# A change to a kernel

A Trainium2 kernel in Tile. Each change is traced through the code before it is run; then its result is given, and at the end why.

## The inputs

From the reference program:

~~~python
D_MODEL = 1024
BATCH = 1
SEQ = 512
DEPTH = 2
D_FF = 2816
NORM_EPS = 1e-6
FFN_RES_WEIGHT = 0.5
D_CONV = D_MODEL
CONV_WIDTH = 31
CONV_LN_EPS = 1e-5
MLA_HEADS = 8
Q_LORA = 512
KV_LORA = 256
QK_NOPE = 128
QK_ROPE = 64
V_HEAD = 128
ROPE_THETA = 10000.0
Q_BLOCK = 128
IN_COLS = 2 * D_CONV + Q_LORA + KV_LORA + QK_ROPE
OUT_COLS = D_CONV + MLA_HEADS * V_HEAD
RWKV_HEAD = 64
RWKV_HEADS = D_MODEL // RWKV_HEAD
DECAY_LORA = 64
AAA_LORA = 64
GATE_LORA = 128
RWKV_GN_EPS = 64e-5
N_SHIFT_MIX = 6
kernel_name = 'hybrid_conv_mla_rwkv7_macaron'
~~~

The reference program's inputs, by name, type and shape:

~~~text
x: float32 [1, 512, 1024]
positions: int32 [1, 512]
ffn_norm: float32 [2, 2, 1024]
ffn_w_gate: float32 [2, 2, 1024, 2816]
ffn_w_up: float32 [2, 2, 1024, 2816]
ffn_w_down: float32 [2, 2, 2816, 1024]
mix_norm_even: float32 [1, 1024]
w_in: float32 [1, 1024, 2880]
conv_w: float32 [1, 31, 1024]
conv_b: float32 [1, 1024]
conv_ln_g: float32 [1, 1024]
conv_ln_b: float32 [1, 1024]
q_norm: float32 [1, 512]
w_uq: float32 [1, 512, 1536]
kv_norm: float32 [1, 256]
w_ukv: float32 [1, 256, 2048]
w_out: float32 [1, 2048, 1024]
mix_norm_odd: float32 [1, 1024]
time_mu: float32 [1, 6, 1024]
w_r: float32 [1, 1024, 1024]
w_k: float32 [1, 1024, 1024]
w_v: float32 [1, 1024, 1024]
w_o: float32 [1, 1024, 1024]
w0: float32 [1, 1024]
w1: float32 [1, 1024, 64]
w2: float32 [1, 64, 1024]
a0: float32 [1, 1024]
a1: float32 [1, 1024, 64]
a2: float32 [1, 64, 1024]
g1: float32 [1, 1024, 128]
g2: float32 [1, 128, 1024]
k_k: float32 [1, 1024]
k_a: float32 [1, 1024]
r_k: float32 [1, 16, 64]
ln_x_g: float32 [1, 1024]
ln_x_b: float32 [1, 1024]
final_norm: float32 [1024]
~~~

## The kernel

This version passes the check below. Parts that the changes do not touch are left out, as marked.

~~~python
from contextlib import ExitStack, contextmanager
from itertools import zip_longest
import numpy as np
import concourse.bass as bass
import concourse.tile as tile
from concourse import mybir
from concourse.masks import make_identity
F32 = mybir.dt.float32
F32R = mybir.dt.float32r
I32 = mybir.dt.int32
AF = mybir.ActivationFunctionType
ALU = mybir.AluOpType
AX = mybir.AxisListType
P = 128
T = 512
D = 1024
KD = D // P
DFF = 2816
NJ = DFF // P
NORM_EPS = 1e-6
C = 64
NC = T // C
RAW, UNIT = 8, 4
DVE_CONV = 2
AHEAD = 3
# ... lines 26 to 33 stand in the diff
class Weights:
    def __init__(self, k, src, nblocks, name):
        self.k, self.src, self.n, self.name = k, src, nblocks, name
        self.q = self.loaded = 0
        self.raws, self.raw, self.hi, self.lo = [], None, None, None
    def load(self):
# ... lines 40 to 43 left out
        self.raws.append(raw)
        self.loaded += m
    def next(self, n=1):
        k, nc, q = self.k, self.k.nc, self.q
        if q % RAW == 0:
            if self.loaded == q:
                self.load()
            self.raw = self.raws.pop(0)
        if q % UNIT == 0:
            m = min(UNIT, self.n - q)
            part = self.raw[:, (q % RAW) * P : (q % RAW + m) * P]
            self.hi = k.wpool.tile([P, UNIT * P], F32R, tag="whi", name=f"{self.name}h{q}", bufs=k.nsplit)
            self.lo = k.wpool.tile([P, UNIT * P], F32R, tag="wlo", name=f"{self.name}l{q}", bufs=k.nsplit)
            nc.scalar.copy(out=self.hi[:, : m * P], in_=part)
            nc.vector.tensor_sub(self.lo[:, : m * P], part, self.hi[:, : m * P].bitcast(F32))
        self.q += n
        s = slice((q % UNIT) * P, (q % UNIT + n) * P)
        return self.hi[:, s], self.lo[:, s]
class Trunk:
    def __init__(self, tc, ctx, vecs):
        self.tc, self.nc = tc, tc.nc
        nc = self.nc
        self.cpool = ctx.enter_context(tc.tile_pool(name="consts", bufs=1))
        self.dram = ctx.enter_context(tc.tile_pool(name="scratch", bufs=1, space=bass.MemoryType.DRAM))
        self.vecs, self.vec = vecs, {}
        self.load_vectors(self.cpool, "norms")
        self.ident = self.cpool.tile([P, P], F32, name="ident")
        make_identity(nc, self.ident)
        self.ones = self.cpool.tile([P, P], F32, name="ones")
        nc.gpsimd.memset(self.ones, 1.0)
        self.mhalf = self.cpool.tile([P, 8], F32, name="mhalf")
        nc.scalar.activation(out=self.mhalf, in_=self.ones[:, 0:8], func=AF.Copy, scale=-0.5)
        self.rest_mu = self.cpool.tile([P, 6 * KD], F32, name="rest_mu")
        nc.vector.tensor_scalar(out=self.rest_mu, in0=self.col("time_mu", 0, 6 * KD), scalar1=-1.0, scalar2=1.0, op0=ALU.mult, op1=ALU.add)
        self.x = [self.cpool.tile([P, T], F32, name=f"x{f}") for f in range(KD)]
        self.n = 0
        self.nraw, self.nsplit = 3, 4
        self.wpool = ctx.enter_context(tc.tile_pool(name="weights", bufs=1))
        self.xpool = ctx.enter_context(tc.tile_pool(name="operands", bufs=1))
    @contextmanager
    def phase(self, name, bufs, banks):
        self.bufs = bufs
        with self.tc.tile_pool(name=name, bufs=1, reuse_waits="tile") as self.apool:
            with self.psum_banks(name, banks):
                yield
    @contextmanager
    def psum_banks(self, name, banks):
        self.banks = banks
        with self.tc.tile_pool(name=name + "_ps", bufs=1, space=bass.MemoryType.PSUM, reuse_waits="tile") as self.ps:
            yield
    def tile(self, name, tag="t", dt=F32, n=T):
        self.n += 1
        if tag == "xs":
            return self.xpool.tile([P, n], dt, tag=tag, name=f"{name}_{self.n}", bufs=16)
        return self.apool.tile([P, n], dt, tag=tag, name=f"{name}_{self.n}", bufs=self.bufs[tag])
    def small(self, name, n=4, dt=F32):
        self.n += 1
        return self.apool.tile([P, n], dt, tag=f"s{n}", name=f"{name}_{self.n}", bufs=self.bufs.get(f"s{n}", 8))
    def psum(self, name, tag="ps"):
        self.n += 1
        return self.ps.tile([P, T], F32, tag=tag, name=f"{name}_{self.n}", bufs=self.banks[tag])
    def col(self, name, k=0, n=1):
        part, c, _ = COLS[name]
# ... lines 107 to 118 left out
    def split(self, src, name, tag):
        hi, lo = self.tile(name + "h", tag, F32R), self.tile(name + "l", tag, F32R)
        self.nc.scalar.copy(out=hi, in_=src)
        self.nc.vector.tensor_sub(lo, src, hi.bitcast(F32))
        return hi, lo
    def sum_squares(self, tiles, tag="t"):
        nc = self.nc
        sqs = []
        for x in tiles:
            sq = self.tile("sq", tag)
            nc.scalar.activation(out=sq, in_=x, func=AF.Square)
            if len(sqs) == 2:
                nc.vector.tensor_add(sqs[0], sqs[0], sqs.pop())
            sqs.append(sq)
        return sqs
    def token_mean(self, addends, count, tag="pt", eps=0.0):
        nc = self.nc
        ps = self.psum("tf", tag)
# ... lines 137 to 147 left out
    def spread_psum(self, r, tag="t", bank="pt"):
# ... lines 149 to 152 left out
        ps = self.psum("bc", bank)
        nc.tensor.matmul(ps, lhsT=self.ones, rhs=dg, start=True, stop=True)
        return ps
    def await_norm(self, gain, last=False):
        self.n += 1
        self.gain, self.last, self.xs = gain, last, []
        self.squares = [self.cpool.tile([P, T], F32, tag="r", name=f"r{self.n}", bufs=2)]
    def finished(self, f):
# ... lines 161 to 163 left out
        if self.last:
            self.xs.append(self.tile("xg", "xs"))
        else:
            self.xs.append((self.tile("xh", "xs", F32R), self.tile("xl", "xs", F32R)))
            hi, lo = self.xs[-1]
            nc.scalar.activation(out=hi, in_=self.x[f], func=AF.Copy, scale=g)
            nc.vector.scalar_tensor_tensor(out=lo, in0=self.x[f], scalar=g, in1=hi.bitcast(F32), op0=ALU.mult, op1=ALU.subtract)
# ... lines 171 to 194 left out
    def dense_group(self, n, w, xs, tag="ps"):
        out = [self.psum("grp", tag) for _ in range(n)]
        for k, x in enumerate(xs):
            for ps in out:
                self.product(ps, w.next(), x, k == 0, k == len(xs) - 1)
        return out
    def ffn_body(self, name, gu, w_down, coming, out):
        nc = self.nc
        xs = self.xs
        dn = Weights(self, w_down, NJ * KD, name + "dn")
        first = self.dense_group(2 * FIRST, gu, xs)
        r, _ = self.norm()
# ... lines 207 to 222 left out
        for f in range(KD):
# ... lines 224 to 229 left out
            if self.last and f == 5:
                half = self.turned(0)
# ... lines 232 to 255 left out
        nc.scalar.copy(out=sw[0:64, :], in_=src[64:128, :])
        nc.scalar.copy(out=sw[64:128, :], in_=src[0:64, :])
# ... lines 258 to 304 left out
        nc.scalar.copy(out=out.rearrange("p (f u) -> p f u", f=2), in_=a.rearrange("p (u f) -> p f u", f=2))
        return out
    def conv_taps(self, c):
        nc = self.nc
        n, row = T // 2, T // 2 + 3
        ps, e = self.psum("cv", "pt"), self.tile("ce", "p")
        out = self.tile("cv", "cv")
        for half in range(2):
# ... lines 313 to 318 left out
            xs = []
# ... lines 320 to 332 left out
    def mixer_body(self, w_in, w_uq, w_uk, w_uv, w_out_attn, w_out_conv, coming):
        nc = self.nc
        scale = (128 + 64) ** -0.5
        xs = self.xs
# ... lines 337 to 340 left out
        def gated(c):
            ps = []
            for tag in ("ps", "sc"):
                ps.append(first.pop(0) if first else self.psum("cag", tag))
                if c > 1 or c == 1 and tag == "sc":
                    self.dense(ps[-1], w, xs)
            t = self.tile("gl")
            nc.vector.tensor_mul(t, ps[1], r)
            nc.scalar.activation(out=t, in_=t, func=AF.Tanh, scale=0.5)
            nc.vector.scalar_tensor_tensor(out=t, in0=t, scalar=1.0, in1=r, op0=ALU.add, op1=ALU.mult)
            return ps[0], t
        hc = []
        for c in range(DVE_CONV):
            pa, t = gated(c)
            hc.append(self.tile("hc", "cy"))
            nc.vector.scalar_tensor_tensor(out=hc[c], in0=pa, scalar=0.5, in1=t, op0=ALU.mult, op1=ALU.mult)
        for i in range(6):
            ps = self.psum("lat")
            self.dense(ps, w, xs)
            z.append(self.tile("z", "cv"))
            nc.scalar.copy(out=z[i], in_=ps)
        ps = self.psum("kpe")
        self.dense(ps, w, xs)
# ... lines 364 to 367 left out
        for par in range(2):
            kpe.append(self.tile("kpe", "a"))
# ... lines 370 to 372 left out
        for c in range(DVE_CONV, KD):
            self.shifted(c, *gated(c))
            if c > DVE_CONV:
                cs.append(self.conv_taps(c - 1))
        cs.append(self.conv_taps(KD - 1))
        conv = self.conv_out([self.conv_direct(c, hc[c]) for c in range(DVE_CONV)] + cs, w_out_conv)
        next(conv)
        wv = Weights(self, w_uv, 16, "wuv")
        v = [[None] * 2 for _ in range(4)]
        for g in range(2):
            wb = [wv.next(4) for _ in range(2)]
            for b in range(4):
                ps = self.psum("v")
# ... lines 386 to 392 left out
                nc.scalar.copy(out=v[b][g], in_=ps)
        wq, wk = Weights(self, w_uq, 12 * 4, "wuq"), Weights(self, w_uk, 16, "wuk")
        def queries(h):
            nonlocal qpe
            if h % 2 == 0:
                ps = self.psum("qpe")
# ... lines 399 to 401 left out
            psq, psk = self.psum("qn"), self.psum("kn")
            self.dense(psq, wq, xq)
            self.dense(psk, wk, xkv)
            qn, kn = self.tile("qn", "xs"), self.tile("kn", "xs")
            nc.scalar.copy(out=qn, in_=psq)
            nc.scalar.copy(out=kn, in_=psk)
            return qn, kn, qpe
        def scores(h, qn, kn, qpe):
            out = []
            for i in range(4):
                n, q = (i + 1) * P, slice(i * P, (i + 1) * P)
                ps = self.psum("sc", "sc")
# ... lines 414 to 417 left out
                nc.vector.tensor_tensor_reduce(out=p[:, :n], in0=ps[:, :n], in1=self.mask[:, T - n :], scale=-scale,
# ... lines 419 to 422 left out
                out.append(p)
            return out
        def values(h, probs):
            po = self.psum("o")
            for i, p in enumerate(probs):
                n, q = (i + 1) * P, slice(i * P, (i + 1) * P)
                pt = self.psum("pt", "pt")
                for b in range(i + 1):
                    nc.tensor.transpose(pt[:, b * P : (b + 1) * P], p[:, b * P : (b + 1) * P], self.ident)
                pT = self.tile("pT")
                nc.scalar.copy(out=pT[:, :n], in_=pt[:, :n])
                for b in range(i + 1):
                    nc.tensor.matmul(po[:, q], lhsT=v[b][h // 4][:, (h % 4) * P : (h % 4 + 1) * P],
                                     rhs=pT[:, b * P : (b + 1) * P], start=(b == 0), stop=(b == i))
            return self.split(po, "o", "xs")
        qpe, os = None, []
        qk = {h: queries(h) for h in range(AHEAD)}
        probs = scores(0, *qk.pop(0))
        for h in range(8):
            if h + AHEAD < 8:
                qk[h + AHEAD] = queries(h + AHEAD)
            after = scores(h + 1, *qk.pop(h + 1)) if h < 7 else None
            os.append(values(h, probs))
            probs = after
            for _ in range(CONV_STEPS.count(h)):
                next(conv)
        for _ in conv:
# ... lines 450 to 452 left out
        self.close(wo, os, MIX_GROUPS, "ps")
    def close(self, w, xs, groups, tag, old=None):
        f = 0
        for n in groups:
            for ps in self.dense_group(n, w, xs, tag):
                self.nc.vector.tensor_add(self.x[f], (old or self.x)[f], ps)
                self.finished(f)
                f += 1
    def conv_out(self, cs, w_out):
# ... lines 462 to 470 left out
        ys = []
        for c, a in enumerate(cs):
            nc.vector.scalar_tensor_tensor(out=a, in0=a, scalar=self.col("conv_ln_g", c), in1=rs, op0=ALU.mult, op1=ALU.mult)
            y, hi, lo = self.tile("cy", "hp", n=T + 6)[:, :T], self.tile("cyh", "cv", F32R), self.tile("cyl", "cy", F32R)
            nc.scalar.activation(out=y.rearrange("p (u f) -> p f u", f=2), in_=a.rearrange("p (f u) -> p f u", f=2), func=AF.Silu,
                                 bias=self.col("conv_ln_b", c))
            nc.vector.tensor_copy(hi, y)
            nc.vector.tensor_sub(lo, y, hi.bitcast(F32))
            ys.append((hi, lo))
        yield
        wo = Weights(self, w_out, KD * KD, "woc")
        for f in range(KD):
            ps = self.psum("wo", "wo")
            self.dense(ps, wo, ys)
            nc.vector.tensor_add(self.x[f], self.x[f], ps)
            yield
    def time_mix(self, src, coming):
        bufs = {"t": 13, "s": 6, "mx": 2, "q": 4, "so0": 2, "so1": 2, "m": 3}
        with self.phase("rwkv", bufs, {"ps": 2, "xy": 4, "pt": 2}):
            self.load_vectors(self.apool, "rwkv")
            self.time_mix_body(src, coming)
    def keep(self, name, dt=F32, n=T):
# ... lines 493 to 499 stand in the diff
            return out
        self.half_w0 = derived("half_w0", self.col("w0", 0, KD), 0.5, 0.0)
        self.half_a0 = derived("half_a0", self.col("a0", 0, KD), 0.5, 0.0)
        self.half_ka = derived("half_ka", self.col("k_a", 0, KD), 0.5, 0.0)
        self.rest_ka = derived("rest_ka", self.col("k_a", 0, KD), -0.5, 1.0)
        self.neg_kk = derived("neg_kk", self.col("k_k", 0, KD), -1.0, 0.0)
        self.resets = self.apool.tile([P, T], F32, tag="resets", name="resets", bufs=1)
# ... lines 507 to 510 left out
        self.pc = self.keep("pc", n=KD * NC).rearrange("p (f c) -> p f c", f=KD)
        self.kbd = self.dram.tile([NC, 2, P, 4, 2, C], F32, name="kbd")
        self.ard = self.dram.tile([NC // 2, 4, P, 2, 2, 2 * C], F32, name="ard")
        self.ebd, self.ud = (self.dram.tile([NC // 2, 2, P, 4, 2 * C], F32, name=n) for n in ("ebd", "ud"))
        self.ld = [self.dram.tile([C, 2, 4, NC, C], F32, name=f"ld{g}") for g in range(2)]
        self.td = [self.dram.tile([P, 32, 32], F32, name=f"td{g}") for g in range(2)]
        self.tnd = [self.dram.tile([64, 32, 32], F32, name=f"tnd{g}") for g in range(2)]
        spill = self.dram.tile([KD, P, T], F32, name="spill")
        for k in range(KD):
            self.nc.sync.dma_start(out=spill[k], in_=self.x[k])
        hid, hg = self.lora_hidden(src["w_lora1"])
        xn = self.x
        w = {n: Weights(self, src[n], m, n) for n, m in
             (("w_r", 64), ("w_k", 64), ("w_v", 64), ("w_o", 64), ("w_g2", 8))}
        high = self.tc.high_priority
        self.yall = self.keep("ys", n=KD * T).rearrange("p (f t) -> p f t", f=KD)
# ... lines 527 to 533 stand in the diff
        nc.vector.tensor_sub(wa[1], raw, wa[0].bitcast(F32))
        vectors = []
        for f in range(KD):
            nc.scalar.copy(out=self.ys[f], in_=next(k))
            with high():
# ... lines 539 to 595 stand in the diff
        self.product(ps, w.next(), hg, True, True)
        if f % 2 == 0:
# ... lines 598 to 604 stand in the diff
            for k in range(KD):
                if len(xs) <= k:
# ... lines 607 to 613 stand in the diff
        nc = self.nc
        hi, lo = (self.tile(n, "xs", F32R) for n in ("xmh", "xml"))
        t = self.tile("mx", "mx")
        nc.scalar.activation(out=t, in_=xn[k], func=AF.Copy, scale=self.rest_mu[:, c : c + 1])
        nc.vector.scalar_tensor_tensor(out=t[:, 1:], in0=xn[k][:, : T - 1], scalar=self.col("time_mu", c), in1=t[:, 1:],
                                       op0=ALU.mult, op1=ALU.add)
        nc.scalar.copy(out=hi, in_=t)
        nc.vector.tensor_sub(lo, t, hi.bitcast(F32))
        return hi, lo
    def decays(self, f, w, hid):
        nc = self.nc
        pw, pa = self.psum("w", "xy"), self.psum("a", "xy")
        for n, (wp, hp) in enumerate(((0, 0), (0, 1), (1, 0))):
            for ps, q in zip((pw, pa), ROWS):
                nc.tensor.matmul(ps, lhsT=w[wp][q], rhs=hid[hp][q], start=n == 0, stop=n == 2)
        k = self.ys[f]
        s, a, gate, nkk = (self.tile(n) for n in ("s", "a", "gate", "nkk"))
# ... lines 631 to 635 left out
        nc.scalar.activation(out=gate, in_=a, func=AF.Identity, scale=self.half_ka[:, f : f + 1], bias=self.rest_ka[:, f : f + 1])
        nc.vector.tensor_mul(k, k, gate)
        nc.scalar.activation(out=gate, in_=nkk, func=AF.Square)
        n = self.small("nk", 8)
        nc.vector.tensor_scalar_max(n, self.head_sums(gate), 1e-24)
        nc.gpsimd.tensor_tensor(out=n, in0=n, in1=self.mhalf, op=ALU.pow)
        return s, a, gate, nkk, n
    def chunk_vectors(self, f, c, a, e, nkk, n):
        nc = self.nc
        g, i = f // 4, f % 4
        pd, be = self.pb[:, f, :T], self.pb[:, f, T:]
        nc.scalar.activation(out=pd, in_=c, func=AF.Exp, scale=-DECAY)
        nc.scalar.activation(out=c, in_=c, func=AF.Exp, scale=DECAY)
        nc.gpsimd.tensor_copy(self.pc[:, f, :], pd[:, C - 1 :: C])
        nc.scalar.copy(out=e.rearrange("p (h v) -> p h v", v=64), in_=n.unsqueeze(2).to_broadcast([P, 8, 64]))
        inv = self.psum("sp", "pt")
        for b in range(4):
            nc.tensor.transpose(inv[:, b * P : (b + 1) * P], e[:, b * P : (b + 1) * P], self.ident)
        nc.vector.tensor_mul(nkk, nkk, inv)
        nc.vector.scalar_tensor_tensor(out=a, in0=a, scalar=1.0, in1=nkk, op0=ALU.add, op1=ALU.mult)
        nc.vector.scalar_tensor_tensor(out=be, in0=a, scalar=-0.5, in1=c, op0=ALU.mult, op1=ALU.mult)
        al, pv = (t.rearrange("p (c t) -> p c t", c=NC) for t in (nkk, pd))
        nc.vector.tensor_mul(al[:, :, 1:], al[:, :, 1:], pv[:, :, : C - 1])
        nc.vector.tensor_mul(c, c, self.ys[f])
        self.by_chunk(self.ard[:, f // 2, :, f % 2, 0], nkk)
        for j in range(2):
            r = ROWS[j]
            self.by_chunk(self.kbd[:, g, r, i, j], c[r])
            self.by_chunk(self.kbd[:, g, r, i, 1 - j], be[r])
        nc.scalar.copy(out=a, in_=self.chunk_products(be, nkk))
        for j in range(2):
            self.nc.sync.dma_start(out=self.ld[g][:, j, i], in_=a[ROWS[1 - j]].rearrange("p (c t) -> p c t", c=NC))
    def receptance(self, f, pr, ro):
        nc = self.nc
        nc.vector.scalar_tensor_tensor(out=self.ys[f], in0=pr, scalar=self.col("r_k", f), in1=self.ys[f], op0=ALU.mult, op1=ALU.mult)
        nc.vector.tensor_mul(ro, pr, self.pb[:, f, :T])
        return ro
    def readout(self, f, ro):
        nc = self.nc
        self.by_chunk(self.ard[:, f // 2, :, f % 2, 1], ro)
        eb = self.tile("eb", "s")
        nc.vector.tensor_mul(eb.rearrange("p (c t) -> p c t", c=NC), self.chunk_products(self.pb[:, f, T:], ro).rearrange("p (c t) -> p c t", c=NC),
                             self.col("mask", C, C).unsqueeze(1).to_broadcast([P, NC, C]))
        self.by_chunk(self.ebd[:, f // 4, :, f % 4], eb)
    def by_chunk(self, out, t):
        self.nc.sync.dma_start(out=out.rearrange("c p t -> p c t"), in_=t.rearrange("p (c t) -> p c t", c=out.shape[0]))
    def chunk_products(self, a, b):
        ps = self.psum("ab")
        for c in range(NC):
            t = slice(c * C, c * C + C)
            for j in range(2):
                self.nc.tensor.matmul(ps[ROWS[1 - j], t], lhsT=a[ROWS[j], t], rhs=b[ROWS[j], t], start=True, stop=True)
        return ps
    def solve(self, g):
        nc = self.nc
        lt = self.tile("ls", "q", n=1024).rearrange("p (s t) -> p s t", s=32)
        tt = self.tile("ts", "q", n=1024).rearrange("p (s t) -> p s t", s=32)
        for h in range(2):
            s = slice(32 * h, 32 * h + 32)
            self.nc.sync.dma_start(out=lt[64 * h : 64 * h + 64], in_=self.ld[g][s, :, :, :, s].rearrange("s j i c t -> (j i c) s t"))
        nc.gpsimd.memset(tt, 0.0)
        nc.gpsimd.memset(tt.rearrange("p s t -> p (s t)")[:, ::33], 1.0)
        for j in range(31):
            shape = [P, j + 1, 31 - j]
# ... lines 700 to 706 stand in the diff
            tn = self.tile("tn", f"so{g}", n=256).rearrange("p (t s) -> p t s", s=32)
            nc.scalar.copy(out=tn[0:64], in_=tt[0:64, :, t].rearrange("p s t -> p t s"))
            self.nc.sync.dma_start(out=self.tnd[g][:, t], in_=tn[0:64])
    def merge(self, g):
        nc = self.nc
        us = [self.tile("u", "q", n=2 * T).rearrange("p (x t) -> p x t", t=C) for _ in range(2)]
        for n, u in enumerate(us):
            nc.gpsimd.memset(u, 0.0)
            for j in range(2):
                for h in range(2):
                    s, x = slice(32 * h, 32 * h + 32), 64 * h + 32 * j + 16 * n
                    self.nc.sync.dma_start(out=u[ROWS[1 - j]][s, :, s], in_=self.td[g][x : x + 16].rearrange("x s t -> s x t"))
        lq, tq, uq, zq = (self.tile(n).rearrange("p (x t) -> p x t", t=32) for n in ("lq", "tq", "uq", "zq"))
        for n in range(4):
            q, x = slice(32 * n, 32 * n + 32), slice(16 * n, 16 * n + 16)
            self.nc.sync.dma_start(out=lq[q], in_=self.ld[g][0:32].rearrange("s j i c t -> s (j i c) t")[:, x, 32:64])
            self.nc.sync.dma_start(out=tq[q], in_=self.tnd[g][x].rearrange("x t s -> t x s"))
            self.nc.sync.dma_start(out=uq[q], in_=self.td[g][64 + 16 * n : 80 + 16 * n].rearrange("x s t -> s x t"))
        ps = self.psum("z")
        for x in range(16):
            for n in range(4):
                q = slice(32 * n, 32 * n + 32)
                nc.tensor.matmul(ps[q, 32 * x : 32 * x + 32], lhsT=lq[q, x], rhs=tq[q, x], start=True, stop=True)
        nc.scalar.copy(out=zq.rearrange("p x t -> p (x t)"), in_=ps)
        for n in range(4):
            q, j = slice(32 * n, 32 * n + 32), n // 2
            rows = slice(64 - 64 * j, 96 - 64 * j)
            ps = self.psum("u", "pt")
            for x in range(16):
                nc.tensor.matmul(ps[rows, 32 * x : 32 * x + 32], lhsT=zq[q, x], rhs=uq[q, x], start=True, stop=True)
            nc.scalar.copy(out=us[n % 2][rows, :, 32:64], in_=ps[rows].rearrange("p (x t) -> p x t", t=32))
        for i in range(4):
            self.by_chunk(self.ud[:, g, :, i], us[i // 2][:, NC * (i % 2) : NC * (i % 2) + NC].rearrange("p c t -> p (c t)"))
    def values(self, f, pv):
        nc = self.nc
        uv = self.uv[:, f]
        for j in range(2):
            nc.gpsimd.memset(uv[ROWS[1 - j], :, j], 0.0)
        vf = self.tile("vf")
        nc.scalar.copy(out=vf, in_=pv)
        ps = self.psum("vt")
        for c in range(NC):
            for j in range(2):
                h = slice(64 * j, 64 * j + 64)
                nc.tensor.matmul(ps[h, c * 64 : c * 64 + 64], lhsT=vf[:, c * C : c * C + C], rhs=self.col("center", 64 * j, 64),
                                 start=True, stop=True)
        for j in range(2):
            h = slice(64 * j, 64 * j + 64)
            nc.scalar.copy(out=uv[h, :, j], in_=ps[h].rearrange("p (c v) -> p c v", c=NC))
        ps = self.psum("bo", "pt")
        nc.tensor.matmul(ps, lhsT=self.col("same", 0, P), rhs=self.ys[f], start=True, stop=True)
        y = self.ys[f]
        nc.vector.tensor_mul(y, vf, ps)
    def head_sums(self, x):
        ps = self.psum("hs")
# ... lines 762 to 765 left out
    def lora_hidden(self, w_lora):
# ... lines 767 to 770 left out
        hs = [self.psum("hl", t) for t in ("xy", "xy", "ps", "ps")]
        for k in range(KD):
            w = raw[k // 4][:, (k % 4) * 256 : (k % 4 + 1) * 256]
            for shift in range(2):
                wm = self.wpool.tile([P, UNIT * P], F32R, tag=("whi", "wlo")[shift], name=f"wm{k}{shift}", bufs=self.nsplit)
                wh, wl = wm[:, :256], wm[:, 256:]
                for i, cols in ((1, slice(0, 64)), (4, slice(64, P)), (5, slice(P, 256))):
# ... lines 778 to 782 left out
                for n in range(2):
                    q = slice(P * n, P * n + P)
                    self.product(hs[2 * n + shift], (wh[:, q], wl[:, q]), self.xs[k], k == 0, k == KD - 1)
            if k == 2:
                r, _ = self.norm()
        xn = self.x
        for k in range(KD):
            nc.vector.scalar_tensor_tensor(out=xn[k], in0=self.x[k], scalar=self.col("mix_norm_odd", k), in1=r, op0=ALU.mult, op1=ALU.mult)
        t = self.tile("hid")
        hid, gate = ([self.keep(n + p, F32R) for p in "hl"] for n in ("hid", "hg"))
        def combine(t, cur, prev):
            before = self.tile("hp")
            nc.vector.tensor_mul(t, cur, r)
            nc.vector.tensor_mul(before, prev, r)
            nc.vector.tensor_add(t[:, 1:], t[:, 1:], before[:, : T - 1])
        combine(t, *hs[:2])
        nc.scalar.activation(out=t[0:64], in_=t[0:64], func=AF.Tanh)
        nc.scalar.copy(out=hid[0], in_=t)
        nc.vector.tensor_sub(hid[1], t, hid[0].bitcast(F32))
        t = self.tile("hg")
# ... lines 803 to 805 left out
        nc.scalar.copy(out=gate[0], in_=t)
        nc.vector.tensor_sub(gate[1], t, gate[0].bitcast(F32))
        return hid, gate
    def turned(self, h):
        ps = [self.psum("xt", "ps" if h == 0 or b < 3 else "pt") for b in range(4)]
        for i in range(4):
            for b in range(4):
                self.nc.tensor.transpose(ps[b][:, i * P : (i + 1) * P], self.xs[4 * h + i][:, b * P : (b + 1) * P], self.ident)
        return ps
    def final(self, out, ps):
# ... lines 816 to 818 left out
        for i, p in enumerate(ps):
            h, b = i // 4, i % 4
            y = self.tile("y")
            if i % 2:
                nc.scalar.activation(out=y, in_=p, func=AF.Copy, scale=r[:, b : b + 1])
            else:
# ... lines 825 to 836 stand in the diff
                  for n, (t, m) in enumerate(tags)]
        for s in states:
            for j in range(2):
                self.nc.gpsimd.memset(s[ROWS[j], :, 1 - j], 0.0)
        return states
    def place(self, name, p, b):
        return self.k.tile(name, "t" if (p, b) == (0, 0) else "xs")
    def load(self, p, b):
        ar = [self.place("ar", p, b).rearrange("p (i j t) -> p i j t", i=2, j=2) for _ in range(2)]
# ... lines 846 to 853 left out
    def half(t, r=slice(0, P)):
        return t[r, 0:256].rearrange("p (i v) -> p i v", i=4)
    def before(self, c, b):
        k, nc = self.k, self.nc
        lo, hi = ROWS
# ... lines 859 to 863 left out
        now = slice(C * (c % 2), C * (c % 2) + C)
        ps = k.psum("bt")
        for i in range(4):
            nc.tensor.transpose(ps[:, i * P : i * P + P], kb[:, i].rearrange("p j t -> p (j t)"), k.ident)
        bt = k.tile("bt")
        nc.scalar.copy(out=bt, in_=ps)
        ps = k.psum("G")
        for i, j, r, x in self.pairs:
            nc.tensor.matmul(ps[r, P * i : P * i + P], lhsT=kb[r, i, j], rhs=ar[i // 2][r, i % 2, :, now], start=True, stop=True)
        m = self.half(k.tile("m", "m", n=256))
        ps = ps.rearrange("p (i t) -> p i t", i=4)
        def mask(r, part):
            return k.col("mask", C * part, C)[r].unsqueeze(1).to_broadcast([r.stop - r.start, 4, C])
        nc.vector.tensor_mul(m, ps[:, :, 0:C], mask(slice(0, P), 0))
        for j in range(2):
            nc.scalar.copy(out=kb[ROWS[1 - j], :, j], in_=eb[ROWS[1 - j], :, now])
            nc.vector.tensor_mul(kb[ROWS[j], :, j], ps[ROWS[j], :, C:], mask(ROWS[j], 1))
        xy = k.psum("xy", "xy")
        for i in range(4):
            nc.tensor.matmul(xy[lo, P * i : P * i + P], lhsT=m[:, i], rhs=k.uv[:, 4 * b + i, c].rearrange("p j v -> p (j v)"),
                             start=i == 0, stop=False, skip_group_check=True)
        nc.tensor.matmul(xy[hi, 0:2], lhsT=m[:, 0], rhs=k.zero, start=True, stop=False, skip_group_check=True)
        self.ready[c, b] = [a[:, :, :, now] for a in ar], kb, bt, xy
    def chain(self, c, b, ar, kb, bt, xy):
        k, nc, half = self.k, self.nc, self.half
        lo, hi = ROWS
# ... lines 890 to 896 left out
        old, new = (self.states[b][(c + n) % 2] for n in range(2))
        fs = slice(4 * b, 4 * b + 4)
        xp = k.tile("xp")
        xv = xy.rearrange("p (i j v) -> p i j v", i=4, j=2)
        if c:
            for i in range(4):
                for j in range(2):
                    nc.tensor.matmul(xy[ROWS[j], P * i : P * i + P], lhsT=ar[i // 2][:, i % 2, j],
                                     rhs=old[:, i].rearrange("p j v -> p (j v)"), start=False, stop=False, skip_group_check=True)
        for j in range(2):
            nc.scalar.copy(out=half(xp, ROWS[1 - j]), in_=xv[lo, :, j])
        yield
        tx = k.psum("tx", "pt")
        for i, j, r, x in self.pairs:
            nc.tensor.matmul(tx[x, 64 * i : 64 * i + 64], lhsT=u[x, i], rhs=xp[x, 64 * i : 64 * i + 64], start=True, stop=True)
        for j in range(2):
# ... lines 913 to 930 stand in the diff
        nc.scalar.copy(out=y[ROWS[c % 2]], in_=xy[hi])
    def group_norm(self, b):
        k, nc, y = self.k, self.nc, self.y[b]
        sq, n = k.tile("ysq"), k.small("gn", 8)
        nc.scalar.activation(out=sq, in_=y, func=AF.Square)
        nc.vector.tensor_reduce(out=n, in_=sq.rearrange("p (h v) -> p h v", h=8), axis=AX.X, op=ALU.add)
# ... lines 937 to 939 left out
        nc.vector.tensor_mul(yh, yh, n.unsqueeze(2).to_broadcast([P, 8, 64]))
        self.normed[b] = y
    def turn(self, p, b):
        k, nc, y = self.k, self.nc, self.normed[b]
        yt = k.psum("yt", "pt")
# ... lines 945 to 947 left out
        fs, ts = slice(4 * b, 4 * b + 4), slice(p * P, p * P + P)
        for i in range(2):
            nc.vector.tensor_mul(g[:, 2 * i : 2 * i + 2], yt[:, 2 * i : 2 * i + 2], k.gate[2 * b + i][:, :, ts])
        nc.vector.tensor_add(k.yall[:, fs, ts], k.yall[:, fs, ts], g)
    def step(self, *now):
        for c, b in now:
            if c + 1 < NC:
                self.before(c + 1, b)
        for _ in zip_longest(*(self.chain(c, b, *self.ready.pop((c, b))) for c, b in now)):
            pass
        for c, b in now:
            if c % 2 == 0 and c:
                self.turn(c // 2 - 1, b)
            if c % 2:
# ... lines 962 to 976 stand in the diff
        k.await_norm("ffn_norm00")
        k.ffn("ffn00", ins["gu00"], ins["dn00"], ("mix_norm_even",), ins["x"])
        k.mixer(ins["positions"], *(ins[n] for n in ("w_in", "w_uq", "w_uk", "w_uv", "w_out_attn", "w_out_conv")), ("ffn_norm01",))
        k.ffn("ffn01", ins["gu01"], ins["dn01"], ("ffn_norm10",))
        k.ffn("ffn10", ins["gu10"], ins["dn10"], ("mix_norm_odd",))
        k.time_mix(ins, ("ffn_norm11",))
        k.ffn("ffn11", ins["gu11"], ins["dn11"], ("final_norm", True), out=out)
COLS = {}
# ... lines 985 to 991 left out
def _col_layout():
    n = 0
    for part, names in PARTS.items():
# ... lines 995 to 998 left out
        PARTS[part] = slice(start, n)
    return n
NCOLS = _col_layout()
def pack_vectors(inp):
# ... lines 1003 to 1006 left out
    def channels(name, a):
        put(name, np.asarray(a).reshape(-1, P).T)
# ... lines 1009 to 1017 left out
    put("conv_w", np.asarray(inp["conv_w"][0]).T.reshape(KD, P, 31)[:DVE_CONV].transpose(1, 0, 2).reshape(P, -1))
    put("conv_d", np.asarray(inp["conv_b"][0]).reshape(KD, P).T[:, :DVE_CONV])
    i = np.arange(P)
    put("diag", i[:, None] // 8 == np.arange(16)[None, :])
    put("conv_b", np.asarray(inp["conv_b"][0]).reshape(2 * KD, 64).T.repeat(2, 0))
# ... lines 1023 to 1038 left out
def pack_blocks(blocks):
    out = np.zeros((-(-len(blocks) // 16), P, 2048), np.float32)
    for q, b in enumerate(blocks):
        out[q // 16, :, (q % 16) * P : (q % 16 + 1) * P] = b
    return out
def grouped(outputs, nk, *sizes):
    n = 0
    while n < len(outputs):
        size, *sizes = sizes or [1]
        yield from ((k, o) for k in range(nk) for o in outputs[n : n + size])
        n += size
def pack_weights(inp):
    def block(w, k, c):
        return w[k * P : (k + 1) * P, c * P : (c + 1) * P]
    out = {}
    for l in range(2):
        for i in range(2):
            g, u, d = (np.asarray(inp[n][l, i]) for n in ("ffn_w_gate", "ffn_w_up", "ffn_w_down"))
            gu = [(w, j) for j in range(NJ) for w in (g, u)]
            out[f"gu{l}{i}"] = pack_blocks([block(w, k, j) for k, (w, j) in grouped(gu, KD, 2 * FIRST)])
            out[f"dn{l}{i}"] = pack_blocks([block(d, j, f) for f in range(KD) for j in range(NJ)])
    w = np.asarray(inp["w_in"][0])
    half = np.arange(32)
    kpe = 2816 + np.concatenate([half, half, 32 + half, 32 + half])
# ... lines 1063 to 1065 left out
    out["w_in"] = pack_blocks([w[k * P : (k + 1) * P][:, c] for k, c in grouped(cols, KD, 3)])
    w = np.asarray(inp["w_uq"][0])
    cols = []
    for pair in range(4):
        a, b = 2 * pair * 192, (2 * pair + 1) * 192
        cols.append(np.concatenate([a + 128 + half, b + 128 + half, a + 160 + half, b + 160 + half]))
        cols += [a + np.arange(P), b + np.arange(P)]
    out["w_uq"] = pack_blocks([w[k * P : (k + 1) * P][:, c] for c in cols for k in range(4)])
    w = np.asarray(inp["w_ukv"][0])
    out["w_uk"] = pack_blocks([block(w, k, 2 * h) for h in range(8) for k in range(2)])
    out["w_uv"] = pack_blocks([block(w, k, 2 * (4 * g + h) + 1) for g in range(2) for k in range(2) for h in range(4)])
    w = np.asarray(inp["w_out"][0])
    out["w_out_attn"] = pack_blocks([block(w, 8 + k, f) for k, f in grouped(list(range(KD)), KD, *MIX_GROUPS)])
    out["w_out_conv"] = pack_blocks([block(w, k, f) for f in range(KD) for k in range(KD)])
    for n in ("w_r", "w_k", "w_v"):
# ... lines 1081 to 1087 stand in the diff
    out["w_wa"] = np.ascontiguousarray(w)
    w = np.asarray(inp["g2"][0])
    out["w_g2"] = pack_blocks([block(w, 0, f) for f in range(KD)])
    return out
def kernel(**inputs):
    import concourse.bacc as bacc
# ... lines 1094 to 1098 left out
    arrays["x"] = np.ascontiguousarray(inp["x"][0].T.reshape(KD, P, T).transpose(1, 0, 2))
    nc = bacc.Bacc("TRN2", target_bir_lowering=False, num_devices=1)
    ins = {k: nc.dram_tensor(k, a.shape, mybir.dt.from_np(a.dtype), kind="ExternalInput").ap() for k, a in arrays.items()}
    out = nc.dram_tensor("out", (T, D), F32, kind="ExternalOutput").ap()
# ... lines 1103 to 1105 left out
    return np.ascontiguousarray(r.results[0]["out"]).reshape(1, T, D)
~~~

## The check

Each version is built for the chip and then run in the instruction-level simulator with its race detector on. The run must end, and the outputs must be finite and agree with the reference within bounds. A version can fail by a data race, a semaphore race, a deadlock, NaN or inf, wrong values, a read of memory that it has not written, or a refusal by the build. The simulator fills memory that was never written with NaN and refuses most reads of bytes that still belong to an earlier tile. Tile gives a tile its slot at its first write; tiles of one tag take their slots in the order in which the code first writes them, while other ready work may be reordered; a deadlock over slots is found when the kernel is built. The race detector takes semaphore waits and drains, with what follows from them, as order. Queue order serves between TensorE's matmuls and transposes, except in the row-tile case below; on another engine it does not order a compute instruction's write after an earlier compute instruction's read, whatever the distance. It also counts as data races, when nothing orders them, two engines on one PSUM bank and 32-partition quadrant, reads included; two matmuls from different row tiles of one tiling mode into one bank and quadrant; and two Pool instructions in which different Q7 cores both read or both write the same 16 partitions, the cores being counted from each operand's start partition. A wait on an engine's compute instruction covers its earlier compute instructions. Most reads of SBUF or PSUM bytes last written under another tensor's name are refused, padding included.

## Change 1, to the kernel above

~~~diff
--- before.py
+++ after.py
@@ -26,8 +26,7 @@
 CONV_STEPS = 0, 1, 1, 2, 3, 4, 5, 6
 FIRST = 2
 MIX_GROUPS = 1, 1, 1, 1, 1, 3
-RWKV_GROUPS = 4, 4
-LAG = 3
+RWKV_GROUPS = 3, 1, 1, 3
 PROJ_GROUPS = {"w_k": (2, 2, 2, 2), "w_r": (2, 2, 2, 2), "w_v": (2, 2, 2, 2)}
 DECAY = float(np.exp(-0.5))
 ROWS = slice(0, 64), slice(64, P)
@@ -493,7 +492,6 @@
         return self.apool.tile([P, n], dt, tag=name, name=name, bufs=1)
     def time_mix_body(self, src, coming):
         nc = self.nc
-        self.background = []
         def derived(name, src, mul, add):
             out = self.keep(name, n=src.shape[1])
             nc.vector.tensor_scalar(out=out, in0=src, scalar1=mul, scalar2=add, op0=ALU.mult, op1=ALU.add)
@@ -527,7 +525,7 @@
         self.ys = [self.yall[:, f] for f in range(KD)]
         uv = self.keep("uv", n=KD * 2 * T).rearrange("p (f t) -> p f t", f=KD)
         self.pb, self.uv = uv, uv.rearrange("p f (c j v) -> p f c j v", c=NC, j=2)
-        k, r, v = (self.project(xn, m, w[n], PROJ_GROUPS[n], pace) for m, n, pace in ((2, "w_k", 2), (0, "w_r", 2), (3, "w_v", 1)))
+        k, r, v = (self.project(xn, m, w[n], PROJ_GROUPS[n]) for m, n in ((2, "w_k"), (0, "w_r"), (3, "w_v")))
         raw, *wa = (self.tile("wa", "q", dt, n=KD * P) for dt in (F32, F32R, F32R))
         self.nc.sync.dma_start(out=raw, in_=src["w_wa"])
         nc.scalar.copy(out=wa[0], in_=raw)
@@ -539,57 +537,49 @@
                 vectors.append(self.decays(f, [t[:, f * P : (f + 1) * P] for t in wa], hid))
                 if f:
                     self.chunk_vectors(f - 1, *vectors[f - 1])
-            if f == 4:
-                self.background.append(self.solve(0))
         with high():
             self.chunk_vectors(7, *vectors[7])
         for f in range(KD):
             ps = next(r)
             with high():
                 self.readout(f, self.receptance(f, ps, self.tile("ro", "s")))
-        self.background.append(self.solve(1))
+            if f in (0, 4):
+                self.solve(f // 4)
         self.gate = [None] * 4
-        chains = Chains(self, w["w_o"])
-        for f in range(0, KD, 2):
-            vs = [next(v), next(v)]
+        chains = Chains(self)
+        for f in range(KD):
+            ps = next(v)
             with high():
-                if f > 3:
-                    chains.step((f // 2 - 2, 0))
-                for n in range(2):
-                    self.values(f + n, vs[n])
-                if f == 0:
-                    self.merge(0)
-            if f == 2:
-                with high():
+                self.values(f, ps)
+                if f in (3, 5):
+                    self.merge(f // 5)
+                if f == 6:
                     chains.before(0, 0)
-                for n in range(4):
-                    self.gated(n, hg, w["w_g2"])
-        self.advance(99)
-        with high():
-            self.merge(1)
+        for f in range(4):
+            self.gated(f, hg, w["w_g2"])
+        chains.before(0, 1)
         for f in range(4, KD):
             self.gated(f, hg, w["w_g2"])
-        with high():
-            chains.step((2, 0))
-            chains.before(0, 1)
         for c in range(NC):
-            with high():
-                chains.step(*((n, b) for n, b in ((c + LAG, 0), (c, 1)) if n < NC))
+            chains.step((c, 0), *((c - 1, 1) for _ in range(c > 0)))
             if c == 1:
                 for k in range(KD):
                     self.nc.sync.dma_start(out=self.x[k], in_=spill[k])
-            if c == NC - 1 - LAG:
-                chains.first_half()
-            if c >= NC - 1 - LAG:
-                chains.partial()
+            if c == NC - 2:
+                gated = [self.split_early(f) for f in range(4)]
+        with high():
+            for f in range(4):
+                self.split_late(f, *gated[f])
+        chains.step((NC - 1, 1))
+        gated += [self.split(self.ys[f], "yo", "xs") for f in range(4, KD)]
         self.await_norm(*coming)
-        self.close(w["w_o"], chains.second_half(), RWKV_GROUPS, "xy")
-    def advance(self, n):
-        while n and self.background:
-            if next(self.background[0], None):
-                n -= 1
-            else:
-                self.background.pop(0)
+        self.close(w["w_o"], gated, RWKV_GROUPS, "xy")
+    def split_early(self, f):
+        return self.split_late(f, self.tile("yoh", "xs", F32R), self.tile("yol", "xs", F32R), slice(0, T - P))
+    def split_late(self, f, hi, lo, ts=slice(T - P, T)):
+        self.nc.scalar.copy(out=hi[:, ts], in_=self.ys[f][:, ts])
+        self.nc.vector.tensor_sub(lo[:, ts], self.ys[f][:, ts], hi[:, ts].bitcast(F32))
+        return hi, lo
     def gated(self, f, hg, w):
         nc = self.nc
         ps = self.psum("g2", "xy")
@@ -598,7 +588,7 @@
             self.gate[f // 2] = self.tile("gate", "q", n=2 * T).rearrange("p (f t) -> p f t", f=2)
         nc.scalar.activation(out=self.gate[f // 2][:, f % 2], in_=ps, func=AF.Copy, scale=self.col("ln_x_g", f))
         nc.vector.scalar_tensor_tensor(out=self.ys[f], in0=self.ys[f], scalar=self.col("ln_x_b", f), in1=ps, op0=ALU.add, op1=ALU.mult)
-    def project(self, xn, m, w, groups, pace):
+    def project(self, xn, m, w, groups):
         xs = []
         for n in groups:
             out = [self.psum("pr", "xy") for _ in range(n)]
@@ -607,7 +597,6 @@
                     xs.append(self.mix_tile(xn, m, k))
                 for ps in out:
                     self.product(ps, w.next(), xs[k], k == 0, k == KD - 1)
-                self.advance(pace)
             yield from out
     def mix_tile(self, xn, i, k):
         c = KD * i + k
@@ -700,7 +689,6 @@
             o = self.tile("so", f"so{g}", n=256)[:, : (j + 1) * (31 - j)].rearrange("p (s t) -> p s t", s=j + 1)
             nc.vector.tensor_mul(o, lt[:, j : j + 1, j + 1 :].to_broadcast(shape), tt[:, : j + 1, j : j + 1].to_broadcast(shape))
             nc.vector.tensor_add(tt[:, : j + 1, j + 1 :], tt[:, : j + 1, j + 1 :], o)
-            yield True
         self.nc.sync.dma_start(out=self.td[g], in_=tt)
         for h in range(4):
             t = slice(8 * h, 8 * h + 8)
@@ -825,12 +813,11 @@
                 nc.vector.tensor_scalar_mul(y, p, r[:, b : b + 1])
             nc.sync.dma_start(out=out[b * P : (b + 1) * P, h * T : (h + 1) * T], in_=y)
 class Chains:
-    def __init__(self, k, w):
-        self.k, self.nc, self.w = k, k.nc, w
+    def __init__(self, k):
+        self.k, self.nc = k, k.nc
         self.pairs = [(i, j, ROWS[j], ROWS[1 - j]) for i in range(4) for j in range(2)]
         self.loaded, self.inverse = [None, None], [None, None]
         self.ready, self.y, self.normed = {}, [None, None], [None, None]
-        self.f = 0
     def start(self, b):
         tags = (("mx", 2), ("mx", 2)) if b == 0 else (("hidh", 1), ("hidl", 1))
         states = [self.k.apool.tile([P, T], F32, tag=t, name=f"state{b}{n}", bufs=m).rearrange("p (i j v) -> p i j v", i=4, j=2)
@@ -913,18 +900,19 @@
             x = ROWS[1 - j]
             nc.scalar.copy(out=k.uv[x, fs, c, j], in_=half(tx, x))
         yield
-        ds = k.psum("ds", "pt")
-        for i, j, r, x in self.pairs:
-            nc.tensor.matmul(ds[r, 64 * i : 64 * i + 64], lhsT=bt[:, P * i + 64 * j : P * i + 64 * j + 64], rhs=k.uv[:, 4 * b + i, c, j],
-                             start=True, stop=True)
-        for j in range(2):
-            r, s = ROWS[j], new[ROWS[j], :, j]
-            inc = half(ds, r)
-            if c:
-                nc.vector.tensor_add(s, inc, old[r, :, j])
-                inc = s
-            nc.vector.tensor_mul(s, inc, k.pc[r, fs, c : c + 1].to_broadcast([64, 4, 64]))
-        yield
+        if c < NC - 1:
+            ds = k.psum("ds", "pt")
+            for i, j, r, x in self.pairs:
+                nc.tensor.matmul(ds[r, 64 * i : 64 * i + 64], lhsT=bt[:, P * i + 64 * j : P * i + 64 * j + 64], rhs=k.uv[:, 4 * b + i, c, j],
+                                 start=True, stop=True)
+            for j in range(2):
+                r, s = ROWS[j], new[ROWS[j], :, j]
+                inc = half(ds, r)
+                if c:
+                    nc.vector.tensor_add(s, inc, old[r, :, j])
+                    inc = s
+                nc.vector.tensor_mul(s, inc, k.pc[r, fs, c : c + 1].to_broadcast([64, 4, 64]))
+            yield
         for i, j, r, x in self.pairs:
             nc.tensor.matmul(xv[hi, i, j], lhsT=kb[:, i, j], rhs=k.uv[:, 4 * b + i, c, j], start=False, stop=True,
                              skip_group_check=True)
@@ -962,15 +950,6 @@
                 self.group_norm(b)
             if c == NC - 1:
                 self.turn(c // 2, b)
-    def first_half(self):
-        self.operands = [self.k.split(self.k.ys[f], "yo", "xs") for f in range(4)]
-    def partial(self):
-        for ps in self.k.dense_group(2, self.w, self.operands, "xy"):
-            x = self.k.x[self.f]
-            self.nc.vector.tensor_add(x, x, ps)
-            self.f += 1
-    def second_half(self):
-        return [self.k.split(self.k.ys[f], "yo", "xs") for f in range(4, KD)]
 def trunk(tc, ins, out):
     with ExitStack() as ctx:
         k = Trunk(tc, ctx, ins["vecs"])
@@ -1081,7 +1060,7 @@
         w = np.asarray(inp[n][0])
         out[n] = pack_blocks([block(w, k, c) for k, c in grouped(list(range(KD)), KD, *PROJ_GROUPS[n])])
     w = np.asarray(inp["w_o"][0])
-    out["w_o"] = pack_blocks([block(w, 4 * h + k, f) for h in range(2) for k, f in grouped(list(range(KD)), 4, *((2, 2, 2, 2), RWKV_GROUPS)[h])])
+    out["w_o"] = pack_blocks([block(w, k, f) for k, f in grouped(list(range(KD)), KD, *RWKV_GROUPS)])
     w = np.concatenate([np.asarray(inp[n][0]) for n in ("w1", "a1", "g1")], 1)
     out["w_lora1"] = np.ascontiguousarray(w.reshape(2, 4, P, 256).transpose(2, 0, 1, 3).reshape(P, 2, 1024))
     w = np.concatenate([np.asarray(inp[n][0]) for n in ("w2", "a2")], 0)
~~~

### Trace

1. The diff in order, without judgement.
   - Constants: `RWKV_GROUPS = 3, 1, 1, 3`; `LAG` goes.
   - `time_mix_body`: `self.background` and the pace argument of `project` go. `solve(0)` and `solve(1)` are issued whole in the `r` loop (tags `q`, `so0`, `so1`; DRAM `ld`, `td`, `tnd`). `merge` runs at v trips 3 and 5 (`q`, `t`, banks `ps`, `pt`). `before(0, 0)` runs at trip 6, `before(0, 1)` after four `gated` calls (banks `xy`).
   - The chain loop pairs `(c, 0)` with `(c - 1, 1)`.
   - `advance` goes. `split_early` and `split_late` are new (tag `xs`). `close` takes all eight operands at once.
   - `solve` loses `yield True`, so it is a plain function.
   - `Chains` loses `w` and `f`. `chain` skips the `ds` block at `c == NC - 1`. `first_half`, `partial` and `second_half` go.
   - `pack_weights`: `w_o` is packed over eight k with `RWKV_GROUPS`.

2. Leftover names. `LAG`, `advance`, `background` and `self.w` have no printed use remaining. `solve` has no other `yield`, so a plain call executes its body. `Chains(self)` matches `__init__(self, k)`. No dangling name shows.

3. Is `w_o` consumed in its packed order? `dense_group` runs k outer and ps inner. `grouped(range(8), 8, 3, 1, 1, 3)` yields k=0 with o=0,1,2, then k=1 with o=0,1,2, to k=7; then o=3, o=4, and o=5,6,7. That is 24+8+8+24 = 64 blocks, matching `("w_o", 64)`. `gated` is ordered f=0..3 then 4..7, so k equals f. The orders agree, and the largest group takes 3 of the 4 `xy` banks.

4. Data for solve and merge. `chunk_vectors(7)` precedes the `r` loop, so every write of `ld[0]` and `ld[1]` is issued before `solve`. `f in (0, 4)` gives `f // 4` = 0 and 1; `f in (3, 5)` gives `f // 5` = 0 and 1. Both solves precede both merges, so `td` and `tnd` are written before they are read. `chain` first runs after both merges, so `ud` is complete.

5. Tag `q`, 4 slots. First writes run: three `wa`, lt0, tt0, lt1, tt1, two us, two us, four gates. The last `wa` tiles end with `decays(7)`; lt and tt end with their solve; the us tiles end with their stores to `ud`. Each later pair waits only for earlier work. The four gates stay until the last `turn` of their half, and nothing in `q` follows them. No cycle here.

6. Does `values` overwrite `pb` too early? `uv` and `pb` are one tile. The last `pb` reads are `receptance(7)` and `readout(7)`, both issued before trip 0 of v, under tracked dependencies. The `pc` copy was taken earlier. This closes.

7. `gated(f)` rewrites `ys[f]` as (ys + b) times the gate. `values(f)` has written `ys[f]` for all eight by then, and `turn` adds later because all `turn` calls sit inside `step`. Gate index `2 * b + i` covers 0..3, all assigned before the loop. The order is right.

8. `xy` banks, 4. At trip 6 the last projection group holds two and `before(0, 0)` takes a third, leaving one for `g2`. At c=0, `step((0, 0))` adds (1,0) to (0,0) and (0,1): three. At c=1, (1,0), (0,1), (2,0), (1,1): four. At c=6, (6,0), (5,1), (7,0), (6,1): four. At c=7, (7,0), (6,1), (7,1): three. Each `before` finds its `ready` key absent and each `pop` finds it present. `close` follows after the chain banks are drained.

9. Chunk coverage. Half 0 runs c=0..7; half 1 runs 0..6 in the loop and 7 afterwards. With `c > 0` false, the first trip has one pair. Nothing is skipped or run twice.

10. The skipped `ds`. At c=7 `new` would be chunk 8's state, which no chain reads. `old` at c=7 is `states[1]`, written as `new` at c=6, where `c < NC - 1` holds. The remaining reads, `kb` and `uv`, do not involve `ds`. `zip_longest` accepts a chain with one yield fewer.

11. Do the partial splits read finished tokens? At c=6, `step` calls `turn(2, 0)` and has called `turn(0, 0)` and `turn(1, 0)`, so tokens 0..383 of f=0..3 are final; `split_early` reads 0..383. At c=7, `turn(3, 0)` fills 384..511 before `split_late`. Half 1's tokens are final after `step((7, 1))`, when the other splits run. Every column of hi and lo is written under its own name. The copies use ScalarE and VectorE on SBUF with dense slices, which is legal.

12. Tag `xs`, 16 slots, is the tightest place. At the end of trip 6 the eight split tiles come before anything trip 7 allocates. Printed: `ar` takes two per pair and half, so (3,0) and (3,1) hold four, making twelve with the splits. `load` and the inverse are partly left out. If one eb and one inverse tile per pair also sit in `xs`, (3,0) keeps ar and u, and (3,1) has ar and eb and adds u in trip 7: 3+4+8 = 15, which fits.

13. Could waiting there close a cycle? `xp` for (7,0) is written after `bt` for (7,1) in tag `t`, and that `bt` needs `kb` of (7,1). If `kb` were a per-chunk `xs` tile, it would stand behind the eight splits, and with the live tiles counted at 4+4+8 it would be the seventeenth, waiting on chains that wait on `xp`. The line giving `kb` its tag is left out, so this remains a risk and not a finding.

14. The closing `xs` demand. Sixteen operand tiles fill the tag while `finished(0)` asks for two more. Those wait for products of group four. The products read only `gated` and weights; their banks are freed by `tensor_add` into `x`, which needs no `xs` tile. Slots therefore come free.

15. Reload of `x`. At c=1 the spilled tensor overwrites `self.x`, whose last readers as `xn` are v's mix tiles, all issued earlier. `close` adds onto the reload. This closes.

16. Weighing. No wrong index, missing write or PSUM bank overload follows from the printed lines. The riskiest new access is `split_early`'s eight `xs` tiles while half 1 still runs; `slice(0, T - P)` after `turn(2, 0)` closes the values, and the slot count fits on the likely reading. The forecast is a pass, with a slot deadlock at build as the main alternative.

Verdict before the run: it passes the check (chance of passing: 75 in 100).

### Result

The version passed the check.

## Why change 1 passed

A near version produced NaN or inf:

~~~text
NonfiniteError: ld0_11303 has 65536 nan elements, 100%
~~~

From that version to this one:

~~~diff
--- before.py
+++ after.py
@@ -538,4 +538,10 @@
                 if f:
                     self.chunk_vectors(f - 1, *vectors[f - 1])
+        with high():
+            self.chunk_vectors(7, *vectors[7])
+        for f in range(KD):
+            ps = next(r)
+            with high():
+                self.readout(f, self.receptance(f, ps, self.tile("ro", "s")))
             if f in (0, 4):
                 self.solve(f // 4)
~~~

The easiest place to break is the moved solve. `solve(g)` starts by loading `self.ld[g][s, :, :, :, s]`. The only printed writer of those bytes is `chunk_vectors`, through `out=self.ld[g][:, j, i]`, where `g, i = f // 4, f % 4`. All of `ld[0]` therefore needs `chunk_vectors` for f 0 to 3, and all of `ld[1]` needs f 4 to 7.

In the passing version, the `w_k` loop issues f 0 to 6 and `self.chunk_vectors(7, *vectors[7])` completes the set. Only then does the loop over `next(r)` reach `if f in (0, 4)`. Both solves follow all their writers, and Tile orders each load after the stores it reads.

The near version lacks that line and the head of the `r` loop, so the `if` falls into the `w_k` loop. At f = 0 it calls `solve(0)` while `if f:` has not yet allowed any `chunk_vectors`.

The message fits exactly. One load of `solve` covers 32 · 2 · 4 · 8 · 32 = 65536 elements of `ld0`, and 100% of them are NaN. The deciding rule comes from the check: memory never written is filled with NaN.

In the older kernel, `solve(0)` was queued at `f == 4`, just after `chunk_vectors(3)`, which protected it there.

On a chip. No chip run of this version is shown, and a pass in the simulator leaves that open.

The trace in hindsight. The forecast was right. Step 4 decided it: "every write of `ld[0]` and `ld[1]` is issued before `solve`", which is what the near version lacks. The counts hold: 64 weight blocks, at most four `xy` banks, tokens 0 to 383 in `split_early`. Steps 12 and 13 rested on left-out lines of `load` and on guessed tags for the inverse, `eb` and `kb`. The pass settles that the `xs` slots close no cycle at build, but not which tiles hold them.

To carry over. When a call that loads a DRAM scratch tensor moves to another loop, list the loop trips that store each part of it that the call loads, and check that the call comes after the last of them, including a final call outside the loop.
